# A change to a kernel

A Trainium2 kernel in raw Bass. Each change is traced through the code before it is run; then its result is given, and at the end why.

## The inputs

From the reference program:

~~~python
D_MODEL = 1024
BATCH = 1
SEQ = 512
DEPTH = 1
CHUNK = 64
N_LEFT_CHUNKS = 8
BAND = (N_LEFT_CHUNKS + 1) * CHUNK
ATT_HEADS = 8
ATT_HEAD_DIM = 64
D_ATT = ATT_HEADS * ATT_HEAD_DIM
D_CONV = D_MODEL // 2
CONV_WIDTH = 3
MAX_REL = 128
N_REL = 2 * MAX_REL + 1
EPS = 1e-6
NEG_BIG = -1e30
IN_SIZES = (D_ATT, D_ATT, D_ATT, D_ATT, D_CONV, D_CONV, D_CONV, D_CONV, D_MODEL, D_MODEL)
IN_COLS = sum(IN_SIZES)
IN_SPLITS = tuple(int(s) for s in np.cumsum(IN_SIZES)[:-1])
DEPTH_2 = 2
HEAD_DIM = 128
N_HEADS_A = 4
A_WIDTH = N_HEADS_A * HEAD_DIM
IDX_HEADS = 8
IDX_DIM = 64
IDX_TOPK_MAX = 256
N_HEADS_B = 4
GLA_DK = 64
GLA_DV = 128
GLA_GATE_RANK = 16
GLA_TAU = 16.0
B_WIDTH = N_HEADS_B * GLA_DV
N_HEADS_C = 8
C_WIDTH = N_HEADS_C * HEAD_DIM
SB_QBLOCK = 128
ROPE_THETA = 500000.0
ROPE_FRACTION = 4
D_FF = 4 * D_MODEL
N_EVEN = (DEPTH_2 + 1) // 2
N_ODD = DEPTH_2 // 2
AB_PROJ = sum(AB_SIZES)
_drawn_inputs = setup_inputs
def setup_inputs(seed=0):
    out = dict(first_inputs(seed))
    for name, value in second_inputs(seed + 1).items():
        if name != "x":
            out[name + "_2"] = value
    return out
def setup_inputs(seed=0):
    import zlib
    import numpy as np
    out = dict(_drawn_inputs(seed))
    spreads = {}
    factors = {'rel_bias': 4.642,
     'conv_b': 4.54,
     'gq_a_2': 8.0,
     'gk_a_2': 8.0,
     'b_gate_2': 2.978,
     'g_gla_2': 6.639,
     'gq_c_2': 8.0,
     'gk_c_2': 8.0}
    for name, (base, spread) in spreads.items():
        noise = np.random.default_rng([zlib.crc32(name.encode()), seed]).standard_normal(out[name].shape)
        drawn = base * np.exp(spread * noise) if base else spread * noise
        out[name] = __import__('jax').numpy.asarray(drawn.astype(out[name].dtype))
    for name, factor in factors.items():
        out[name] = (out[name] * factor).astype(out[name].dtype)
    return out
~~~

## The kernel

This version passes the check below. Parts that the changes do not touch are left out, as marked.

~~~python
from contextlib import ExitStack
import numpy as np
import concourse.bass as bass
from concourse import mybir
P = 128
S = 512
D = 1024
KC = D // P
NT = S // P
TW = 256
CH = 64
NCH = S // CH
EPS = 1e-6
# ... lines 14 to 38 left out
OFF = [0, 128, 384, 768]
# ... lines 40 to 51 left out
        self.st = Step(FFN[f], p)
# ... lines 53 to 72 left out
    def tile(self, k):
        return self._at(self.t0 + k, self.nt)
# ... lines 75 to 85 left out
        self.eng, self.sem, self.done, self.k, self.i, self.per = eng, sem, 0, 0, None, 0
# ... lines 87 to 90 left out
        self.done, self.i, self.k = self.done + n * self.per, None, 0
    def step(self, ins):
        ins.then_inc(self.sem, 1)
        if self.i is None:
            self.done += 1
            self.eng.wait_ge(self.sem, self.done)
        else:
            self.k += 1
            self.eng.wait_ge(self.sem, self.i * self.per + (self.done + self.k))
def build(nc, xT, wst, quart_d, par_d, wg_d, rb_d, small_d, mask_d, tab_d, tok_d, gain_d, twice_d, out):
    with ExitStack() as ctx:
# ... lines 102 to 113 left out
        mh, ml, oh, ol = ch, cl, nh, nl
        wide = sb("wide", [P, 16, S])
        tmp = sb("tmp", [P, 8, S])
# ... lines 117 to 125 left out
        ones = sb("ones", [P, P])
# ... lines 127 to 130 left out
        ps = {b: ctx.enter_context(nc.psum_tensor(f"ps_{b}", [P, S], F))
              for b in ("G0", "G1", "C0", "C1", "C2", "AV", "ST", "SX")}
# ... lines 133 to 139 left out
        acc = [fb[:, n, :] for n in range(2)]
# ... lines 141 to 148 left out
        TOK = [tuple(tokn[:, 8 + 20 * n + 4 * j:12 + 20 * n + 4 * j] for j in range(5)) for n in range(2)]
# ... lines 150 to 165 left out
        w_hi, w_lo = sem("w_hi"), sem("w_lo")
        done = {b: sem(f"done_{b}") for b in ps}
# ... lines 168 to 188 left out
        sq_ready, sq_added, sq_used, acc_set = (sem(n) for n in ("sq_ready", "sq_added", "sq_used", "acc_set"))
        masks_set, rt_set = sem("masks_set"), sem("rt_set")
        r_set, carried = sem("r_set"), sem("carried")
        st_x, st_y, st_applied = sem("st_x"), sem("st_y"), sem("st_applied")
# ... lines 193 to 203 left out
        use, count = {}, {}
# ... lines 205 to 221 left out
        MIDWAY = ((), (3, 4), (7, 8), (11, 12), (15, 16), (19, 20, 21))
        AFTER = ((0, 1, 2), (5, 6), (9, 10), (13, 14), (17, 18), (22, 23))
# ... lines 224 to 227 left out
        for b, key in Z:
# ... lines 229 to 275 left out
        for prev, g in ((None, 0), (8, 1), (10, None)):
            book_group(prev, g)
        for prev in (12, 14, 16, 18):
# ... lines 279 to 286 left out
        def ready(eng, key):
            b, n = use[key]
            passed(eng, done[b], n + 1)
        def release(ins, key):
            ins.then_inc(moved[use[key][0]], 1)
# ... lines 292 to 295 left out
        STAT, SQ = {}, {}
        nst = nsq = 0
        for key in ([("norm", 0), ("norm", 2), ("norm", 1)] + [("gla", p, j) for p in range(2) for j in range(2)]
                    + [("norm", 3), ("norm", 4)]
                    + [("qk", n) for n in range(8, 24)] + [("norm", 5)]):
# ... lines 301 to 304 left out
        ADD_OF = {0: 0, 2: 8, 3: 24, 4: 32, 5: 40}
# ... lines 306 to 337 left out
        def _(sp):
# ... lines 339 to 356 left out
            sp.wait_ge(w_lo, 1)
            load_half(0)
            load_half(1)
            sp.wait_ge(w_lo, 2)
# ... lines 361 to 367 left out
            def pair(i):
                for s in range(2):
                    sp.wait_ge(w_lo, i * 2 + (s - 1))
# ... lines 371 to 387 left out
            def load_tile(t):
                sp.wait_ge(w_lo, t - 1)
# ... lines 390 to 392 left out
            def part_loads(pt):
# ... lines 394 to 396 left out
                sp.wait_ge(w_lo, t0 + 3)
                load_quarter(pt, B11, flat(raw[pt.st.slot(0)]))
                sp.wait_ge(w_lo, t0 + 4)
# ... lines 400 to 448 left out
        def _(pe):
            mm = nc.tensor.matmul
            booked = {}
            def take(key):
                b, n = use[key]
                assert booked.get(b, 0) == n, (key, booked.get(b, 0), n)
                booked[b] = n + 1
                passed(pe, moved[b], n)
# ... lines 457 to 461 left out
            def need_tile(st, k):
                pe.wait_ge(w_lo, st.tile(k) + 1)
# ... lines 464 to 467 left out
            def project(st, k, tile, col, xh, xl, chunks=range(KC), xoff=0, each=None, end=False):
# ... lines 469 to 471 left out
                for c in chunks:
                    if each is not None:
# ... lines 474 to 477 left out
            def project_some(st, k, xh, xl, chunks, first, last):
                o = take_block(st, k) if first else ps[f"G{st.bank(k)}"]
                s, col = st.slot(k // 2), k % 2 * P
                for c in chunks:
                    ins = three(o[:], wh[s][:, c, col:col + P], wl[s][:, c, col:col + P], xh[:, c, :], xl[:, c, :],
                                first and c == chunks[0], last and c == chunks[-1])
                if last:
                    give_block(ins, st, k)
            def project_v(st, k, tile, half, xh=mh, xl=ml, each=None, after=None):
                o = take_block(st, k, after)
                s = st.slot(tile)
                for a in range(2):
                    t = 2 * half + a
                    for c in range(KC):
                        if each is not None:
                            each(KC * a + c)
                        last = three(o[:, a * TW:(a + 1) * TW], xh[:, c, t * P:(t + 1) * P],
                                     xl[:, c, t * P:(t + 1) * P], wh[s][:, c, :],
# ... lines 496 to 509 stand in the diff
                mm(ps["ST"][:], ones[:], acc[0], start=True, stop=True)
                for t in range(NT):
                    ins = mm(ps["SX"][:, t:t + 1], acc[0][:, t * P:(t + 1) * P], ones[:, 0:1], start=True, stop=True)
                ins.then_inc(sq_used, 1)
            def token_scales(r):
                take(("rt", 0))
                pe.wait_ge(r_set, 1)
                for t in range(NT):
                    last = mm(bank_of(("rt", 0))[:, t:t + 1], r[:, t * P:(t + 1) * P], ones[:, 0:1], start=True, stop=True)
                last.then_inc(done[use[("rt", 0)][0]], 1)
            def head_stat(key):
                q = SQ[key]
                if key[0] == "qk":
                    n = key[1] - 8
                    if n:
                        pe.wait_ge(st_x, STAT[key])
                    else:
                        pe.wait_ge(st_applied, STAT[key])
                    pe.wait_ge(sq_low, n + 1)
                    mm(ps["ST"][:], ones_r[:], sq_parts[n % 2][0], start=True, stop=False)
                    mm(ps["ST"][:], ones_r[:], sq_parts[n % 2][1], start=False, stop=True).then_inc(sq_used, 1)
                    return
                pe.wait_ge(st_applied, STAT[key])
                pe.wait_ge(sq_ready, q + 1)
                mm(ps["ST"][:], ones[:], sq[:, q % 2, :], start=True, stop=True).then_inc(sq_used, 1)
            def last_gla_stat():
# ... lines 536 to 538 left out
                mm(bank_of(("stat",))[:], ones[:], sq[:, q % 2, :], start=True, stop=True).then_inc(sq_used, 1)
                pe.sem_inc(done[use[("stat",)][0]], 1)
# ... lines 541 to 570 left out
            for b in ps:
                pe.sem_inc(done[b], 1)
# ... lines 573 to 623 left out
            with pe.Fori(0, 4) as i:
                st = Step("mix1", i)
                qs, ks = tmp[:, 0, :], tmp[:, 1, :]
                def block_(k):
                    if k % 2 == 0:
                        need_tile(st, k // 2)
                    project(st, k, k // 2, k % 2 * P, nh, nl)
# ... lines 631 to 656 left out
                def av():
# ... lines 658 to 665 left out
                    ins.then_inc(done["AV"], 1)
# ... lines 667 to 703 left out
            def perm(r, x):
                take(("perm", r))
                stands(pe, Step("index", 0), r)
                mm(ps["SX"][:], small[:, C_P:C_P + P], x, start=True, stop=True).then_inc(done["SX"], 1)
# ... lines 708 to 715 left out
            ins.then_inc(done[use[("kz",)][0]], 1)
            for k in range(4):
# ... lines 718 to 720 left out
                if k == 0:
                    settled(pe, ("kz",))
                    pe.wait_ge(twice_in, 16)
                    for key, x in ((("perm", "key"), twice_swapped), (("twice",), twice)):
                        take(key)
                        mm(bank_of(key)[:], x, wide[64:128, 15, :], start=True, stop=True).then_inc(
# ... lines 727 to 731 left out
                    last.then_inc(done[use[("iw",)][0]], 1)
                else:
                    perm(k - 1, tmp[:, 2 + (k - 1) % 2, :])
            def index_score(n):
# ... lines 736 to 739 left out
                mm(bank_of(("idx", n))[:, 0:w], wide[rows, hh // 2, t * P:(t + 1) * P], wide[rows, 4, 0:w],
                   start=True, stop=True).then_inc(done[use[("idx", n)][0]], 1)
# ... lines 742 to 745 left out
            for p in range(2):
# ... lines 747 to 753 left out
                def inside(*heads):
                    for a in heads:
                        if a:
                            pe.wait_ge(st_applied, STAT[("gla", 0, 1) if p else ("norm", 1)] + 1)
                        take(("gatt", p, a))
                    for t in range(NT):
                        for a in heads:
# ... lines 761 to 763 left out
                            if t == NT - 1:
                                last.then_inc(done[use[key][0]], 1)
                if p:
                    gate_products(p)
                for k in range(6):
# ... lines 769 to 796 left out
                    if k == 4:
# ... lines 798 to 802 left out
                        for c in range(NCH - 1):
# ... lines 804 to 810 left out
                            if c in (2, 3, 5, 6):
                                last.then_inc(done[use[key][0]], 1)
# ... lines 813 to 824 left out
                for c in range(1, NCH):
                    for a in range(2):
# ... lines 827 to 831 left out
                        if c == NCH - 1:
                            last.then_inc(done[use[key][0]], 1)
            def part_block(st, key, chunks):
                s, o = st.slot(1), bank_of(key)
                col = slice(0, P) if key == ("third",) else slice(P, 2 * P)
                for c in chunks:
                    ins = three(o[:], wh[s][:, c, col], wl[s][:, c, col], oh[:, c, :], ol[:, c, :], c == 0, c == KC - 1)
                return ins
            def attention_group(name, g, hd, prev, qk0, need, set_at=0, first_blocks=None, ahead=None):
# ... lines 841 to 844 left out
                def block_(k, tile, col, each=None):
                    if k % 2 == 0:
                        need_tile(st, tile)
                    if k < 4 and name == "stick":
                        project(st, k, tile, col, mh, ml, each=each)
                    else:
                        project_v(st, k, tile, k % 2, each=each, after=k - 2 if name == "stick" and g == 0 else None)
# ... lines 852 to 858 left out
                def upright(g, k):
                    hd, pair = 8 + 2 * g + k // 2, k % 2
                    keys = ("qT", hd), ("kT", hd)
                    if not pair:
                        if hd == 8:
                            pe.wait_ge(st_applied, STAT[("gla", 1, 0)] + 1)
# ... lines 865 to 867 left out
                    for a, key in enumerate(keys):
# ... lines 869 to 871 left out
                        if pair:
                            ins.then_inc(done[use[key][0]], 1)
                    if not pair:
                        ins.then_inc(q_turn, 1)
                def do_av(x, hh):
# ... lines 877 to 888 left out
                    last.then_inc(done[use[("av", hh)][0]], 1)
                def do_scores(x):
                    if name == "dsa":
                        settled(pe, ("qT", prev + x))
                        settled(pe, ("kT", prev + x))
                    else:
                        pe.wait_ge(x_set, set_at - 2 + 2 * x)
                    scores(prev + x, qkbuf[2 * x], qkbuf[2 * x + 1], slice(0, P))
                def do_turns(x):
                    turns(prev + x, need(prev + x))
# ... lines 899 to 901 left out
                if prev is not None:
                    do_scores(0)
                if hd is None:
                    so_, standing, mixed = ahead
                    need_tile(so_, 0)
                    for c in standing[:3]:
                        mixed(c)
                    project_some(so_, 0, oh, ol, standing[:3], True, False)
                    if name == "stick":
                        pe.wait_ge(st_applied, STAT[("qk", 23)] + 1)
                        do_scores(1)
                    for c in standing[3:]:
                        mixed(c)
                    project_some(so_, 0, oh, ol, standing[3:], False, False)
                    if name == "dsa":
                        do_scores(1)
                    c = OUT_CHUNK(prev)
                    def both(c, last):
                        mixed(c)
# ... lines 921 to 928 stand in the diff
                            part_block(so_, key, range(KC // 2))
# ... lines 930 to 939 stand in the diff
                    do_turns(0)
                    project_some(so_, 1, oh, ol, standing[4:], False, False)
                    do_turns(1)
# ... lines 943 to 947 left out
                if name == "dsa":
                    block_(0, 0, 0, None if g else last_stats)
                    if g:
# ... lines 951 to 959 stand in the diff
                    block_(3, 1, P)
                    upright(g, 0)
                    block_(4, 2, 0)
                    upright(g, 1)
                    if prev is not None:
                        do_turns(1)
                    block_(5, 2, P)
# ... lines 967 to 969 left out
                    if prev is not None:
                        do_av(1, prev + 1)
                    return
                if first_blocks is not None:
                    first_blocks()
                    head_stat(("qk", qk0))
                    block_(4, 2, 0, stat_at(8, ("qk", qk0 + 1)))
                    block_(5, 2, P, stat_at(12, ("qk", qk0 + 2)))
                    return
                if name == "stick" and g == 1:
                    block_(0, 0, 0, stat_at(2, ("qk", qk0 - 1)))
# ... lines 981 to 988 stand in the diff
                    block_(1, 0, P)
                    head_stat(("qk", qk0))
                    do_turns(0)
                    block_(2, 1, 0)
                    head_stat(("qk", qk0 + 1))
                    if prev is not None:
                        do_av(0, prev)
                        do_scores(1)
                block_(3, 1, P)
                head_stat(("qk", qk0 + 2))
                block_(4, 2, 0)
                if prev is not None:
                    do_turns(1)
                block_(5, 2, P)
                head_stat(("qk", qk0 + 3))
                if prev is not None:
# ... lines 1005 to 1018 left out
            def rest_of_output(name):
                for k in range(2, 8):
                    st = Step(name, k // 4)
                    if k % 2 == 0:
                        need_tile(st, k % 4 // 2)
# ... lines 1024 to 1030 stand in the diff
            for g in range(2):
                attention_group("dsa", g, 8 + 2 * g, 6 + 2 * g if g else None, 0, softmaxed)
            attention_group("dsa", 2, None, 10, 0, softmaxed,
                            ahead=(Step("outab", 0), [4, 5, 6, 7, 0, 1], mixed0))
            rest_of_output("outab")
            def up_block(pt, k, each=None):
                st, s, col = pt.st, pt.up_slot(k // 2), k % 2 * P
                if k % 2 == 0:
                    need_tile(st, k // 2)
                o = take_block(st, k)
                for c in range(KC):
                    if each is not None:
# ... lines 1043 to 1096 left out
            def layer(f):
                for p in range(4):
# ... lines 1099 to 1118 left out
                    if pt.first:
                        pe.wait_ge(st_applied, STAT[("norm", (3, 5)[f])] + 1)
# ... lines 1121 to 1132 left out
            def first_stick_blocks():
                st, end = Step("stick", 0), Part(0, 3)
                def some(blocks, chunks):
                    for c in chunks:
                        pe.wait_ge(n_lo, 8 * LO_OF[4] + c + 1)
                        for k in blocks:
                            o, s, col = ps[EARLY.get(k, f"G{st.bank(k)}")], st.slot(k // 2), k % 2 * P
                            ins = three(o[:], wh[s][:, c, col:col + P], wl[s][:, c, col:col + P], mh[:, c, :], ml[:, c, :],
                                        c == 0, c == KC - 1)
                            if c == KC - 1:
                                give_block(ins, st, k)
                need_tile(st, 0)
                take_block(st, 0)
                take_block(st, 1)
                some((0, 1), range(2))
                pe.wait_ge(acc_added, end.added(6))
# ... lines 1149 to 1158 stand in the diff
                some((2, 3), range(4, KC))
            layer(0)
            pe.wait_ge(masks_set, 1)
# ... lines 1162 to 1164 left out
            attention_group("stick", 4, None, 18, 0, broken, 16,
                            ahead=(Step("outc", 0), [0, 1, 2, 3, 4, 5], mixed1))
            rest_of_output("outc")
            layer(1)
        @block.scalar
        def _(act):
            A = nc.scalar.activation
            chain = Tally(act, act_step)
            def split(st, k, kb=None):
                kb = 2 * k if kb is None else kb
                s = st.slot(k + 1)
                act.wait_ge(raw_full[s], st.tile_use(k + 1) * 16 + 16)
                passed(act, done["G1"], st.block_use(kb))
                A(wh[s][:], raw[s][:], ACT.Copy).then_inc(w_hi, 1)
# ... lines 1179 to 1191 left out
            def square(key, src):
                q, m = SQ[key], STAT[key]
                after_norm = [k for k in STAT if STAT[k] == m - 1][0][0] == "norm"
                act.wait_ge(sq_used, m if after_norm else m - 1)
                high = key[0] == "qk"
                A(sq_parts[key[1] % 2][0] if high else sq[:, q % 2, :], src, ACT.Square).then_inc(sq_ready, 1)
            def rsqrt(key, root=ROOT):
                y, y2, ms = root
                act.wait_ge(st_x, STAT[key] + 1)
# ... lines 1201 to 1207 left out
            def feed(n, c, odd):
                if not isinstance(c, int):
                    act.sem_inc(carried, 1)
                A(chunk(mh, c), chunk(h, c), ACT.Copy, scale=col_at(GAIN[n], c)).then_inc(n_hi, 1)
                for a in range(2 if n == 2 else 1):
                    j, b = (c * 2 + a, a) if n == 2 else (c, odd)
                    act.wait_ge(sq_added, j + (ADD_OF[n] - 1))
                    if not isinstance(c, int):
                        act.sem_inc(carried, 1)
# ... lines 1217 to 1328 left out
                    split(st, t, 4 * t)
            def out_projection(name, n):
# ... lines 1331 to 1339 stand in the diff
                    with act.Fori(0, 2) as i:
                        part(i)
# ... lines 1342 to 1349 left out
            rsqrt(("norm", 2))
            rsqrt(("norm", 1))
# ... lines 1352 to 1365 left out
            def index_relu(n):
                t, _ = IDX[n]
                w = (t + 1) * P
                ready(act, ("idx", n))
                if n >= 2:
                    act.wait_ge(idx_acc, n - 1)
                A(sq[:, n % 2, 0:w], bank_of(("idx", n))[:, 0:w], ACT.Relu, scale=0.125).then_inc(
                    moved[use[("idx", n)][0]], 1)
            eb, qe, qm, km, kd = (wide[:, n, :] for n in range(8, 13))
            vg = wide[:, 13:15, :].rearrange("p a n -> p (a n)").rearrange("p (t n) -> p t n", t=NT)
            for p in range(2):
# ... lines 1377 to 1380 left out
                ready(act, ("gate", p))
                A(tmp[:, 2, :], ps["SX"][:], ACT.Identity, bias=par[:, BGATE + p:BGATE + p + 1]).then_inc(moved["SX"], 1)
                settled(act, ("gate", p))
                chain.step(A(tmp[:, 3, :], tmp[:, 2, :], ACT.Abs))
                chain.step(A(tmp[:, 3, :], tmp[:, 3, :], ACT.Exp, scale=-1.0))
# ... lines 1386 to 1392 stand in the diff
                    if k == 1:
                        act.wait_ge(g_scan, 3 * p + 1)
                        A(eb, tmp[:, 3, :], ACT.Exp, scale=1 / 16).then_inc(g_exp, 1)
                        act.wait_ge(g_scan, 3 * p + 2)
                        A(qm, tmp[:, 2, :], ACT.Exp, scale=1 / 16).then_inc(g_exp, 1)
# ... lines 1398 to 1403 stand in the diff
                    elif k in (2, 3):
                        values_out(wide[:, 11 + k, :], st, k, k - 2)
                    elif k == 4:
                        ready(act, ("turnk", p))
                        A(Sb[:, 0:S], ps["C0"][:], ACT.Copy).then_inc(moved["C0"], 1)
                        if p == 0:
# ... lines 1410 to 1421 stand in the diff
                    act.wait_ge(idx_acc, 24)
                for a in range(2):
                    ready(act, ("gout", p, a))
# ... lines 1425 to 1430 left out
            def attention_group(name, g, hd, prev, qk0, soft):
                st = Step(name, g)
                def evac_qk(n, k):
                    if qk0 + n >= 10:
                        act.wait_ge(st_applied, STAT[("qk", qk0 + n - 2)] + 1)
# ... lines 1436 to 1462 left out
                def raw_block(k):
# ... lines 1464 to 1470 left out
                    ss, whole = TOK[n % 2][0], sq[:, (SQ[("gla", 1, 0)] + n) % 2, :]
# ... lines 1472 to 1494 left out
                so_ = Step("outc", 0)
# ... lines 1496 to 1514 left out
                if soft:
# ... lines 1516 to 1530 left out
                    if g == 0:
                        for a in range(2):
                            act.wait_ge(o_set, a + 1)
                            A(oh[:, 6 + a, :], fb[:, a, :], ACT.Copy).then_inc(o_hi, 1)
# ... lines 1535 to 1612 left out
                if not soft and g == 3:
                    act.wait_ge(raw_full[s], so_.tile_use(1) * 16 + 16)
# ... lines 1615 to 1621 left out
            def layer(f):
# ... lines 1623 to 1710 left out
                act.wait_ge(sq_used, STAT[("norm", 4)])
# ... lines 1712 to 1728 left out
        def _(pool):
            g = nc.gpsimd
            g.memset(ones[:], 1.0).then_inc(consts_set, 1)
            def add_squares(n, c, odd):
                for a in range(2 if n == 2 else 1):
                    j, b = (c * 2 + a, a) if n == 2 else (c, odd)
                    pool.wait_ge(sq_ready, j + (SQ[("norm", n)] + 1))
                    pool.wait_ge(sq_added, j + (ADD_OF[n] - (1 if n == 2 else 0)))
                    g.tensor_tensor(acc[a], acc[a], sq[:, (SQ[("norm", n)] + b) % 2, :], ALU.add).then_inc(sq_added, 1)
            def clear(n):
                pool.wait_ge(sq_used, STAT[("norm", n)])
                for a in range(2 if n == 2 else 1):
                    g.memset(acc[a], 0.0).then_inc(acc_set, 1)
# ... lines 1742 to 1744 left out
            def normalise(rec_at, a):
                pool.wait_ge(s_rec, rec_at)
                pool.sem_inc(pool_step, 1)
# ... lines 1748 to 1773 left out
            def split(st, k):
                s = st.slot(k + 1)
                pool.wait_ge(w_hi, st.tile(k + 1) + 1)
                pool.wait_ge(w_lo, st.tile(k + 1))
                for c in range(KC):
                    ins = g.tensor_tensor(wl[s][:, c, :], raw[s][:, c, :], wh[s][:, c, :].bitcast(F), ALU.subtract)
                ins.then_inc(w_lo, 1)
# ... lines 1781 to 1879 left out
                    g.tensor_tensor(x, x, two_masks, ALU.mult).then_inc(diag_set, 1)
            for n in range(16):
# ... lines 1882 to 1887 stand in the diff
                if n >= 2:
                    pool.wait_ge(sq_used, STAT[("qk", 8 + n)] - 1)
                g.tensor_tensor(lo, whole, hi.bitcast(F), ALU.subtract).then_inc(sq_low, 1)
                if n > 4 and n % 2:
                    only_earlier(10 + n // 2)
            so_ = Step("outc", 0)
            s = so_.slot(1)
            for a, ready_ in enumerate((third_hi, w_hi)):
                pool.wait_ge(ready_, so_.tile(1) + 1 if a else 1)
                if a:
                    pool.wait_ge(w_lo, so_.tile(1))
                for c in range(a * KC // 2, (a + 1) * KC // 2):
                    ins = g.tensor_tensor(wl[s][:, c, :], raw[s][:, c, :], wh[s][:, c, :].bitcast(F), ALU.subtract)
                ins.then_inc(w_lo if a else third_lo, 1)
            only_earlier(18)
            out_squares("outc", 5)
            layer(1)
        @block.vector
        def _(dve):
# ... lines 1907 to 1909 left out
            def split(st, k, kb=None):
                s = st.slot(k + 1)
                dve.wait_ge(w_hi, st.tile(k + 1) + 1)
                v.tensor_tensor(wl[s][:], raw[s][:], wh[s][:].bitcast(F), ALU.subtract).then_inc(w_lo, 1)
            def split_part(st, k, a):
                s, x = st.slot(k + 1), slice(a * KC // 2, (a + 1) * KC // 2)
                dve.wait_ge(w_hi, st.tile(k + 1) + 1)
                ins = tt(wl[s][:, x, :], raw[s][:, x, :], wh[s][:, x, :].bitcast(F), ALU.subtract)
                if a:
                    ins.then_inc(w_lo, 1)
# ... lines 1920 to 1925 left out
            def moved_use(ins, key):
                ins.then_inc(moved[use[key][0]], 1)
# ... lines 1928 to 1931 left out
            stt, ts, tt = v.scalar_tensor_tensor, v.tensor_scalar, v.tensor_tensor
            def newton(key, y, root=ROOT):
                y0, y2, ms = root
                dve.wait_ge(st_y, STAT[key] + 1)
                step(stt(out=y2, in0=y2, scalar=-0.5, in1=ms, op0=ALU.mult, op1=ALU.mult))
                return stt(out=y, in0=y2, scalar=1.5, in1=y0, op0=ALU.add, op1=ALU.mult)
            def mean_square(key, n, eps=None):
                dve.wait_ge(sq_used, STAT[key] + 1)
                if eps is None:
                    last = key == ("gla", 1, 1)
                    return ts(LAST_ROOT[2] if last else tmp[:, 7, :], (bank_of(("stat",)) if last else ps["ST"])[:],
                              1.0 / n, EPS, ALU.mult, ALU.add)
                return stt(out=tmp[:, 7, :], in0=ps["ST"][:], scalar=1.0 / n, in1=eps, op0=ALU.mult, op1=ALU.add)
            def applied():
                v.tensor_copy(cols[:, 13:14], eps_c).then_inc(st_applied, 1)
            def rsqrt(key, n, eps=None, meanwhile=lambda: None):
                mean_square(key, n, eps).then_inc(st_x, 1)
# ... lines 1949 to 1955 left out
            def low(n, c):
                dve.wait_ge(n_hi, c + (8 * LO_OF[n] + 1))
                stt(out=chunk(ml, c), in0=chunk(h, c), scalar=col_at(GAIN[n], c), in1=chunk(mh, c).bitcast(F),
                    op0=ALU.mult, op1=ALU.subtract).then_inc(n_lo, 1)
# ... lines 1960 to 1966 left out
            for b in ps:
                dve.sem_inc(moved[b], 1)
# ... lines 1969 to 1973 left out
            def first_sum(c):
                dve.wait_ge(sq_ready, c + 1)
                if c > 1:
                    dve.wait_ge(sq_added, c)
                tt(acc[0], acc[0] if c > 1 else wide[:, 0, :], wide[:, c, :], ALU.add).then_inc(sq_added, 1)
                if c == 1:
                    dve.wait_ge(sq_added, 1)
                    dve.sem_inc(sq_added, 1)
# ... lines 1982 to 2005 left out
            mean_square(("norm", 0), D).then_inc(st_x, 1)
            newton(("norm", 0), tmp[:, 5, :]).then_inc(r_set, 1)
# ... lines 2008 to 2043 left out
            with dve.Fori(0, 4) as i:
# ... lines 2045 to 2101 left out
                dve.sem_inc(moved["AV"], 1)
            chain.end(4)
            with dve.Fori(0, 2) as i:
                st = Step("join1", i)
                chain.loop(i, 8)
                for t in range(2):
                    for c in range(2):
# ... lines 2109 to 2112 left out
                        if c == 0:
                            split_part(st, t, 0)
# ... lines 2115 to 2119 left out
                        if c == 0:
                            split_part(st, t, 1)
                        step(tt(fb[:, 0, :], fb[:, 0, :], fb[:, 1, :], ALU.add))
                        step(ts(at(nh, 0), fb[:, 0, :], 0.5, None, ALU.mult))
                        stt(out=at(nl, 0), in0=fb[:, 0, :], scalar=0.5, in1=at(nh, 0).bitcast(F), op0=ALU.mult,
                            op1=ALU.subtract).then_inc(y_lo, 1)
                        dve.wait_ge(y_lo, i * 4 + (n + 1))
            chain.end(2)
            def residual(name, n):
# ... lines 2129 to 2137 stand in the diff
                            hk = chunk(h, i * 4 + k)
                            if name == "outc" and t and not whole:
                                key = (("third",), ("fourth",))[c]
                                ready(dve, key)
                                moved_use(tt(hk, hk, bank_of(key)[:], ALU.add), key)
# ... lines 2143 to 2148 stand in the diff
                        part(i)
                else:
                    part(0, False)
# ... lines 2152 to 2158 left out
            def rope_add(r, sin, cos_part, dst):
                ready(dve, ("perm", r))
# ... lines 2161 to 2181 left out
            for k in range(5):
                if k == 2:
                    s = st.slot(2)
# ... lines 2185 to 2206 stand in the diff
                    for a, y in enumerate(final_y):
                        x = slice(a * TW, (a + 1) * TW)
                        last = stt(out=y, in0=y2[:, x], scalar=1.5, in1=y0[:, x], op0=ALU.add, op1=ALU.mult)
                    step(last)
                    applied()
                if k == 1:
                    ready(dve, ("perm", "key"))
                    moved_use(tt(tmp[:, 4, :], ps["SX"][:], tabI[1], ALU.mult), ("perm", "key"))
                    ready(dve, ("twice",))
# ... lines 2216 to 2218 left out
                    ready(dve, ("iw",))
                    moved_use(ts(iw[:].rearrange("p t n -> p (t n)"), bank_of(("iw",))[:, 0:32], 8 ** -0.5, None, ALU.mult),
# ... lines 2221 to 2233 left out
            def index_add(n):
                t, hh = IDX[n]
                w = (t + 1) * P
                settled(dve, ("idx", n))
                acc = idx[:, OFF[t]:OFF[t] + w]
                wcol = iw[:, t, hh:hh + 1]
                if hh == 0:
                    ins = ts(acc, sq[:, n % 2, 0:w], wcol, None, ALU.mult)
                else:
                    ins = stt(out=acc, in0=sq[:, n % 2, 0:w], scalar=wcol, in1=acc, op0=ALU.mult, op1=ALU.add)
                ins.then_inc(idx_acc, 1)
                dve.wait_ge(idx_acc, n + 1)
# ... lines 2246 to 2268 left out
            def head_out(p, a, meanwhile=lambda: None, scaled=lambda: None):
                key = ("gout", p, a)
                if p and a:
                    y = LAST_ROOT[0]
                    step(newton(("gla", 1, 1), y, LAST_ROOT))
                    dve.sem_inc(moved[use[("stat",)][0]], 1)
# ... lines 2275 to 2279 left out
                dve.sem_inc(st_applied, 1)
# ... lines 2281 to 2289 left out
            for p in range(2):
# ... lines 2291 to 2307 left out
                tt(wide[:, 12, :].rearrange("p (c t) -> p c t", t=CH), cum[:, :, 63:64].to_broadcast([P, NCH, CH]),
                   cum, ALU.subtract).then_inc(g_scan, 1)
                if p:
# ... lines 2311 to 2317 stand in the diff
                    if p and k == 1:
                        head_out(0, 1)
                    if k == 4:
                        select(*((2, 0, 0), (0, 0, 0))[p])
                        for c in range(NCH - 1):
                            key, col = state_bank(p, c)
                            ready(dve, key)
# ... lines 2325 to 2335 left out
                        for a in range(2):
                            key = ("gatt", p, a)
                            ready(dve, key)
# ... lines 2339 to 2342 left out
                    if p == 0 and k == 4:
                        for n in AFTER[4]:
                            index_add(n)
# ... lines 2346 to 2351 stand in the diff
                        for n in AFTER[k]:
                            index_add(n)
                    if p == 0 and k in (2, 5):
# ... lines 2355 to 2357 left out
                def meanwhile():
                    if p:
                        mean_square(("gla", 1, 1), P).then_inc(st_x, 1)
# ... lines 2361 to 2363 left out
            step(ts(gq_scaled, par[:, GQC:GQC + 1], P ** -0.5, None, ALU.mult))
            suffix = wide[:, 0:3, :].rearrange("p a n -> p (a n)")[:, 0:1280]
            def attention_group(name, g, hd, prev, qk0, soft):
# ... lines 2367 to 2439 left out
                if hd is None:
                    weights(prev, False)
                    weights(prev + 1, last=prev)
                    if soft:
                        dve.wait_ge(w_lo, TILE0["outab"] + 1)
# ... lines 2445 to 2455 left out
                if not soft and g == 0:
                    dve.wait_ge(sq_used, STAT[("norm", 4)] + 1)
                    ts(TOKEN_ROOT[2], ps["SX"][:, 0:NT], 1.0 / D, EPS, ALU.mult, ALU.add).then_inc(st_x, 1)
                    step(ts(far_eps, ps["ST"][:], EPS / D, EPS * EPS, ALU.mult, ALU.add))
                    applied()
                    newton(("norm", 4), rt, TOKEN_ROOT).then_inc(rt_set, 1)
# ... lines 2462 to 2467 left out
                    tt(wl[s][:, 6:8, :], raw[s][:, 6:8, :], wh[s][:, 6:8, :].bitcast(F), ALU.subtract).then_inc(w_lo, 1)
# ... lines 2469 to 2541 left out
            def layer(f):
                def final_add(c):
                    dve.wait_ge(y_turned, c + 1)
                    tt(h[:, c, :], h[:, c, :], ps[BACK[c]][:], ALU.add).then_inc(h_new, 1)
                    dve.wait_ge(h_new, c + 1)
                for p in range(4):
# ... lines 2548 to 2568 left out
                    for k in range(8):
                        if k % 2 == 0 and k < 6:
                            j = k // 2 + 1
                            dve.wait_ge(w_hi, st.tile(j) + 1)
                            subtract(wh[pt.up_slot(j)][:], wl[pt.up_slot(j)][:], raw[st.slot(j)][:]).then_inc(w_lo, 1)
# ... lines 2574 to 2590 left out
                    if pt.first and not f:
                        v.tensor_copy(ones_r[:], ones[:]).then_inc(masks_set, 1)
# ... lines 2593 to 2639 left out
                    subtract(wh[s][:, 4:8, :], wl[s][:, 4:8, :], raw[t % 2][:, 4:8, :]).then_inc(w_lo, 1)
                    if not pt.last:
                        add_up(6, X, 0, 1)
                final_add(0)
                final_add(1)
                low(4, 0)
# ... lines 2646 to 2657 stand in the diff
                for c in range(4, KC):
                    low(4, c)
                    if c + 2 < KC:
                        final_add(c + 2)
# ... lines 2662 to 2666 left out
            residual("outc", 5)
# ... lines 2668 to 2673 left out
def wide_pair(a):
    return a.reshape(2, KC // 2, P, 2, TW).transpose(1, 3, 2, 0, 4).reshape(D, S)
def weight_stream(x):
    w, parts = x["w_in"][0], []
    Q, K, V, ZA, GB, GC, U, ZC, GA, GG = (512 * n for n in (0, 1, 2, 3, 4, 5, 6, 7, 8, 10))
    parts += [wide_pair(w[:, V:V + 512]), w[:, ZA:ZA + 512], w[:, GA:GA + D]]
# ... lines 2680 to 2707 left out
    whole = tiles(np.concatenate(parts, 1))
    assert whole.shape[0] in (N_TILES, N_TILES - 1), whole.shape
    if whole.shape[0] < N_TILES:
        whole = np.concatenate([whole, np.zeros((1,) + whole.shape[1:], whole.dtype)], 0)
# ... lines 2712 to 2770 left out
~~~

## The check

Each version is built for the chip and then run in the instruction-level simulator with its race detector on. The run must end, and the outputs must be finite and agree with the reference within bounds. A version can fail by a data race, a semaphore race, a deadlock, NaN or inf, wrong values, a read of memory that it has not written, or a refusal by the build. The simulator fills memory that was never written with NaN and refuses most reads of bytes that still belong to an earlier tile. The race detector takes semaphore waits and drains, with what follows from them, as order. Queue order serves between TensorE's matmuls and transposes, except in the row-tile case below; on another engine it does not order a compute instruction's write after an earlier compute instruction's read, whatever the distance. It also counts as data races, when nothing orders them, two engines on one PSUM bank and 32-partition quadrant, reads included; two matmuls from different row tiles of one tiling mode into one bank and quadrant; and two Pool instructions in which different Q7 cores both read or both write the same 16 partitions, the cores being counted from each operand's start partition. A wait on an engine's compute instruction covers its earlier compute instructions. Most reads of SBUF or PSUM bytes last written under another tensor's name are refused, padding included.

## Change 1, to the kernel above

~~~diff
--- before.py
+++ after.py
@@ -496,14 +496,15 @@
                                      wl[s][:, c, :], c == 0, c == KC - 1)
                 give_block(last, st, k)
             def norm_stat(n):
-                pe.wait_ge(sq_added, ADD_OF[n] + (2 * KC if n == 2 else KC))
-                if n == 2:
-                    take(("sum2",))
-                    mm(ps["AV"][:], ones[:], acc[1], start=True, stop=True).then_inc(done["AV"], 1)
-                    pe.sem_inc(sq_used, 1)
+                pe.wait_ge(sq_added, ADD_OF[n] + (2 * KC - 1 if n == 2 else KC))
                 if n:
                     pe.wait_ge(st_applied, STAT[("norm", n)])
                 mm(ps["ST"][:], ones[:], acc[0], start=True, stop=True).then_inc(sq_used, 1)
+                if n == 2:
+                    take(("sum2",))
+                    pe.wait_ge(sq_added, ADD_OF[n] + 2 * KC)
+                    mm(ps["AV"][:], ones[:], acc[1], start=True, stop=True).then_inc(done["AV"], 1)
+                    pe.sem_inc(sq_used, 1)
             def norm_and_token_stat(n):
                 pe.wait_ge(sq_added, ADD_OF[n] + KC)
                 pe.wait_ge(st_applied, STAT[("norm", n)])
@@ -921,8 +922,9 @@
                         for k in range(2):
                             project_some(so_, k, oh, ol, [c], False, last)
                     if name == "stick":
-                        project_some(so_, 1, oh, ol, standing, True, False)
+                        project_some(so_, 1, oh, ol, standing[:4], True, False)
                         do_turns(0)
+                        project_some(so_, 1, oh, ol, standing[4:], False, False)
                         pe.wait_ge(third_lo, 1)
                         for key in (("third",), ("fourth",)):
                             take(key)
@@ -930,10 +932,7 @@
                         do_turns(1)
                         do_av(0, prev)
                         do_av(1, prev + 1)
-                        need_tile(so_, 1)
-                        part_block(so_, ("third",), (4, 5))
                         both(c, False)
-                        part_block(so_, ("fourth",), (4, 5))
                         both(c + 1, True)
                         return
                     project_some(so_, 1, oh, ol, standing[:4], True, False)
@@ -951,9 +950,7 @@
                         upright(0, 2)
                         upright(0, 3)
                     block_(1, 0, P)
-                    if prev is not None:
-                        do_turns(0)
-                    block_(2, 1, 0)
+                    block_(2, 1, 0, (lambda c: do_turns(0) if c == 5 else None) if g else None)
                     if prev is not None:
                         do_av(0, prev)
                         do_scores(1)
@@ -981,8 +978,8 @@
                     block_(1, 0, P)
                     do_turns(0)
                     block_(2, 1, 0, stat_at(3, ("qk", qk0)))
+                    do_scores(1)
                     head_stat(("qk", qk0 + 1))
-                    do_scores(1)
                     do_av(0, prev)
                 else:
                     block_(0, 0, 0)
@@ -1024,7 +1021,7 @@
                     if name == "outc" and k in (2, 3):
                         key = (("third",), ("fourth",))[k - 2]
                         take_block(st, k)
-                        part_block(st, key, (6, 7)).then_inc(done[use[key][0]], 1)
+                        part_block(st, key, range(KC // 2, KC)).then_inc(done[use[key][0]], 1)
                         pe.sem_inc(done[f"G{st.bank(k)}"], 1)
                     else:
                         project(st, k % 4, k % 4 // 2, k % 2 * P, oh, ol)
@@ -1149,10 +1146,9 @@
                 for f in range(4, KC):
                     pe.wait_ge(h_new, f - 3)
                     turn_back(f, BACK[f])
-                some((0, 1), (2,))
                 need_tile(st, 1)
-                some((2, 3), range(3))
-                some((0, 1, 2, 3), (3,))
+                some((2, 3), range(2))
+                some((0, 1, 2, 3), (2, 3))
                 some((0, 1), (4, 5, 6))
                 norm_and_token_stat(4)
                 some((0, 1), (7,))
@@ -1331,9 +1327,10 @@
                 act.wait_ge(sq_used, STAT[("norm", n)])
                 def part(i, whole=True):
                     st = Step(name, i)
+                    tile_at = {(0 if whole else -1): 0, (2 if whole or name != "outc" else 1): 1}
                     for k in range(4):
-                        if k == 2 or whole and k == 0:
-                            split(st, k // 2)
+                        if k in tile_at:
+                            split(st, tile_at[k], 2 * tile_at[k])
                         stands(act, st, k)
                         feed(n, i * 4 + k, k % 2)
                 if name == "out1":
@@ -1386,7 +1383,7 @@
                 A(tmp[:, 3, :], tmp[:, 3, :], ACT.Ln, bias=1.0).then_inc(g_log, 1)
                 for k in range(6):
                     if p == 0:
-                        for n in MIDWAY[k]:
+                        for n in MIDWAY[k][2 if k == 5 else 0:]:
                             index_relu(n)
                     if k == 4:
                         split(st, 2)
@@ -1398,6 +1395,8 @@
                         A(km, tmp[:, 2, :], ACT.Exp, scale=-1 / 16).then_inc(g_exp, 1)
                         act.wait_ge(g_scan, 3 * p + 3)
                         A(kd, kd, ACT.Exp, scale=1 / 16).then_inc(g_exp, 1)
+                        if p == 0:
+                            index_relu(AFTER[1][0])
                         split(st, 1)
                         if p:
                             rsqrt(("gla", 0, 1))
@@ -1410,12 +1409,15 @@
                             for n in AFTER[4]:
                                 index_relu(n)
                         functions(TANH)
+                        if p == 0:
+                            for n in MIDWAY[5][:2]:
+                                index_relu(n)
                         if p:
                             act.wait_ge(st_applied, STAT[("gla", 0, 1)] + 1)
                         stands(act, st, k)
                         A(tmp[:, 5, :], Sb[:, 512:1024], ACT.Tanh, scale=0.5).then_inc(g_silu, 1)
                     if p == 0 and k != 4:
-                        for n in AFTER[k]:
+                        for n in AFTER[k][1 if k == 1 else 0:]:
                             index_relu(n)
                 split(Step("dsa", 0) if p else Step("gla", 1), 0)
                 if p == 0:
@@ -1882,6 +1884,8 @@
                 st, q = Step("stick", n // 4), SQ[("qk", 8 + n)]
                 whole, (hi, lo) = sq[:, q % 2, :], sq_parts[n % 2]
                 stands(pool, st, n % 4)
+                if n == 1:
+                    pool.wait_ge(w_lo, st.tile(2) + 1)
                 g.tensor_tensor(whole, tmp[:, n % 2, :], tmp[:, n % 2, :], ALU.mult).then_inc(sq_whole, 1)
                 pool.wait_ge(sq_whole, n + 1)
                 pool.wait_ge(sq_ready, q + 1)
@@ -2129,9 +2133,8 @@
                 def part(i, whole=True):
                     st = Step(name, i)
                     for t in range(2):
-                        if name == "outc" and t and not whole:
-                            dve.wait_ge(w_lo, st.tile(2))
-                        if t or whole:
+                        sooner = name == "outc" and not whole
+                        if whole or t and not sooner:
                             split(st, t)
                         for c in range(2):
                             k = 2 * t + c
@@ -2143,6 +2146,9 @@
                                 dve.sem_inc(moved[f"G{st.bank(k)}"], 1)
                             else:
                                 moved_block(tt(hk, hk, ready_block(st, k), ALU.add), st, k)
+                            if sooner and k == 1:
+                                dve.wait_ge(w_lo, st.tile(2))
+                                split(st, 1)
                             low(n, i * 4 + k)
                 if name == "out1":
                     with dve.Fori(0, 2) as i:
@@ -2185,22 +2191,23 @@
                     dve.wait_ge(w_hi, st.tile(2) + 1)
                     tt(wl[s][:, :, 0:P], raw[s][:, :, 0:P], wh[s][:, :, 0:P].bitcast(F), ALU.subtract).then_inc(w_lo, 1)
                 if k == 0:
-                    split(st, 0)
+                    split_part(st, 0, 0)
+                    dve.wait_ge(sq_used, STAT[("norm", 2)] + 1)
+                    step(ts(tmp[:, 4, :], ps["ST"][:], EPS / D, EPS * EPS, ALU.mult, ALU.add))
                     ready(dve, ("sum2",))
-                    dve.wait_ge(sq_used, STAT[("norm", 1)] + 1)
-                    step(ts(tmp[:, 4, :], ps["ST"][:], EPS / D, EPS * EPS, ALU.mult, ALU.add))
                     stt(out=tmp[:, 7, :], in0=ps["AV"][:], scalar=1.0 / D, in1=tmp[:, 4, :], op0=ALU.mult,
                         op1=ALU.add).then_inc(st_x, 1)
+                    split_part(st, 0, 1)
                     newton(("norm", 2), r2).then_inc(r_set, 1)
                     dve.wait_ge(r_set, 2)
                     dve.sem_inc(moved["AV"], 1)
                     dve.sem_inc(st_applied, 1)
-                    mean_square(("norm", 1), D).then_inc(st_x, 1)
                 if k:
                     moved_block(tt(tmp[:, 3 - k % 2, :], ready_block(st, k - 1), r2, ALU.mult), st, k - 1)
                 else:
                     ready(dve, ("kz",))
                     moved_use(tt(wide[:, 15, :], bank_of(("kz",))[:], r2, ALU.mult), ("kz",))
+                    mean_square(("norm", 1), D).then_inc(st_x, 1)
                     y0, y2, ms = ROOT
                     dve.wait_ge(st_y, STAT[("norm", 1)] + 1)
                     step(stt(out=y2, in0=y2, scalar=-0.5, in1=ms, op0=ALU.mult, op1=ALU.mult))
@@ -2311,7 +2318,7 @@
                     select(1, 1, 0)
                 for k in range(6):
                     if p == 0:
-                        for n in MIDWAY[k]:
+                        for n in MIDWAY[k][2 if k == 5 else 0:]:
                             index_add(n)
                     if k < 2 and (k or not p):
                         query_key(k)
@@ -2346,6 +2353,9 @@
                         close_index(2)
                     if k >= 4:
                         moved_block(tt(so[k - 4], ready_block(st, k), r2, ALU.mult), st, k)
+                    if p == 0 and k == 4:
+                        for n in MIDWAY[5][:2]:
+                            index_add(n)
                     if k == 4:
                         silu(p, 0)
                     if p == 0 and k != 4:
@@ -2646,12 +2656,12 @@
                 final_add(2)
                 low(4, 1)
                 add_up(6, X, 0, 1)
-                low(4, 2)
-                final_add(3)
                 dve.wait_ge(second_hi, 1)
                 subtract(wh[1 - s][:, 0:4, :], wl[1 - s][:, 0:4, :], raw[1 - t % 2][:, 0:4, :])
                 dve.wait_ge(w_hi, t + 2)
                 subtract(wh[1 - s][:, 4:8, :], wl[1 - s][:, 4:8, :], raw[1 - t % 2][:, 4:8, :]).then_inc(w_lo, 1)
+                final_add(3)
+                low(4, 2)
                 low(4, 3)
                 final_add(4)
                 final_add(5)
~~~

### Trace

1. Hunks, in order.
- H1 `norm_stat`: for n=2 the ST matmul moves first, waiting `sq_added` one count lower; the AV matmul follows.
- H2, H3 stick tail on PE: block 1's projection is split around `do_turns(0)`; `need_tile(so_, 1)` and two `part_block(..., (4, 5))` go.
- H4 dsa: `do_turns(0)` moves inside `block_(2, ...)`.
- H5: `do_scores(1)` precedes `head_stat`.
- H6 `rest_of_output`: third/fourth take chunks 4..7.
- H7 `first_stick_blocks`: chunk order of blocks 0..3.
- H8 ACT `out_projection`: the outc split moves from k=2 to k=1.
- H9 to H12 ACT: `index_relu` 5, 19, 20 move earlier (`sq`, `idx_acc`).
- H13 Pool: new `w_lo` wait at n=1.
- H14, H15 DVE `residual`: the outc split moves earlier.
- H16 DVE k=0: `split` becomes two `split_part`; ST wait lowered; `mean_square(("norm", 1))` moves later.
- H17, H18 DVE: `index_add` 19, 20 move.
- H19 DVE: `final_add(3)`, `low(4, 2)` follow the subtracts.

2. H1, counts. STAT order: norm0=0, norm2=1, norm1=2. ADD_OF[2]=8. Pool `add_squares` has j=2c+a: acc[0] takes even j, acc[1] odd; add j brings `sq_added` to 9+j. The last acc[0] add is j=14, giving 23 = 8+16-1, the new wait. j=15 gives 24, awaited before the AV matmul. Each add waits `sq_added` ≥ j+7, so j=15 may run beside j=14, but one engine posts both and a wait on its instruction covers earlier ones. Add j=15 writes acc[1] and reads `sq`; the ST matmul reads acc[0]. Disjoint.

3. H1, `sq_used`. Is `pe.sem_inc(sq_used, 1)` ordered with the ST increment? The Trainium skill, "PSUM — Partial Sum Buffer", warns that a sequencer increment is no completion signal: it can fire while an earlier matmul is in flight. New sequence: ST matmul `.then_inc(sq_used, 1)` (intended 1→2), `take(("sum2",))`, `pe.wait_ge(sq_added, 24)`, AV matmul, `pe.sem_inc` (→3). DVE now waits `sq_used` ≥ STAT[norm2]+1 = 2, then reads `ps["ST"]`. Before the change it waited ≥ 3, which needs both increments, so their order was irrelevant. Now value 2 can come from either. Between the ST matmul and the `sem_inc` PE waits on `moved["AV"]` (in `take`) and on Pool's `sq_added`. Pool's add j=15 waits only `sq_ready` and `sq_added`; neither depends on this ST matmul. In printed lines nothing makes PE wait for its own matmul. So the sequencer increment can lift `sq_used` from 1 to 2 while the ST matmul is still running, and DVE's wait at 2 is met by a different increment.

4. Does `take` close step 3? `passed(pe, moved[b], n)` waits for the release of AV's previous use, from the mix1 phase (`dve.sem_inc(moved["AV"], 1)` before join1). That release is earlier than norm 2's sum and cannot follow the ST matmul. The body of `passed` is left out. The other printed PE `sem_inc` sites: `last_gla_stat` increments `done[...]` by sequencer while the data is guarded by `sq_used` from the matmul alone; H6 puts the engine increment on `done[use[key][0]]` and the sequencer one on `done["G.."]`. In those the two kinds sit on separate semaphores; `sq_used` at value 2 now mixes them. The suspicion stands.

5. Consequence. If value 2 comes from the `sem_inc`, `ts(tmp[:, 4, :], ps["ST"][:], ...)` reads ST unordered with the PE write of that bank: a data race downstream of the ambiguous wait. The wait precedes the read.

6. H16, rest. `ready(dve, ("sum2",))` still precedes the `ps["AV"]` read, on `done["AV"]` attached to the matmul. `split_part(st, 0, 0)` carries no increment, part 1 posts `w_lo` once and covers part 0: count unchanged. `mean_square(("norm", 1))` waits `sq_used` ≥ 3, which needs both increments. It writes tmp[:, 7, :] after `dve.wait_ge(r_set, 2)`, which follows `newton`'s reads. ACT's `rsqrt(("norm", 1))` waits `st_x` ≥ 3, now behind `ready(dve, ("kz",))`; whether kz needs ACT work queued after that `rsqrt` lies in omitted lines. kz already depended on `r2` at its consumer only.

7. H2, H3, H6. Block 1: `standing[:4]` with first=True starts at chunk 0; `standing[4:]` = 4, 5 continue without start; `both` finishes. If `do_turns` used the G bank the group would break; its banks are left out, and a G block is held by `take_block`. third/fourth: chunks 0..3, then 4..7 with stop at c=7, eight chunks each. The removed `need_tile(so_, 1)` is replaced by `need_tile(st, k % 4 // 2)` at k=2, tile 1 of outc step 0. `oh`, `ol` chunks 4, 5 were awaited by `mixed(c)`.

8. H8, H14, H15. outc, not whole: `tile_at` = {-1: 0, 1: 1}; ACT splits at k=1 with kb=2·1=2, equal to the old default. It waits `done["G1"]` at `block_use(2)`, guarding `wh[s]` of tile 2+1's slot; the arithmetic of `block_use` is left out. ACT ran `feed` for k=0 first, so DVE's `low(n, 0)` proceeds, adds k=1, then waits `w_lo` and `w_hi`. ACT's split needs `raw_full` and `done["G1"]`, not DVE's later work. One split per engine as before. For other names `whole or t and not sooner` equals `t or whole`.

9. H9 to H12, H17, H18. ACT order stays ascending: 3, 4, 5 (moved inside k=1), 6; 15, 16, 17, 18, 19, 20, then 21, 22, 23. DVE: AFTER[4] = 17, 18, then 19, 20 inside k=4, then 21. `idx_acc` ≥ n-1 still guards `sq[:, n % 2]`. New dependency: ACT's `split(st, 1)` now waits behind relu 5 (`idx_acc` ≥ 4, add 3, in MIDWAY[1] at the head of DVE's k=1). Relu 20 needs add 18, which precedes DVE's `silu(p, 0)`. Relu 19, 20 need PE scores 19, 20, whose place is left out; if they sit before block 5 with only `need_tile` ahead, the w_lo producer's place decides.

10. H7, H19. DVE order: low 0, 1, subtracts (`w_lo`), `final_add(3)`, `low(4, 2)`. PE: `turn_back` f=4..7 needs `h_new` 1..4, so f=7 needs `final_add(3)`, now after the subtracts. Those wait `second_hi` and `w_hi` ≥ t+2 from ACT, whose lines are left out. Blocks 2, 3 start at c=0 and run 0, 1, 2, 3, 4..7; blocks 0, 1 run 0..7, each once. `n_lo` is awaited per chunk.

11. H4, H5, H13. `do_turns(0)` fires once, at c=5, only for g=1 where prev is set; `project_v` calls `each` with 0..15, so 5 occurs once. H13 adds a wait on Pool; the tile-2 `w_lo` must not depend on `sq_low` ≥ 2, and PE's `head_stat(qk0 + 1)` runs inside block 4, after `need_tile` of tile 2. No cycle there.

12. Weighing. The printed lines show one fault: `sq_used` = 2 is reachable by the ST matmul's completion or by `pe.sem_inc`, with no order between them, and DVE now waits at exactly 2. It arises at norm 2, earlier than every other changed region, and is structural on every schedule. The ST read race follows it. Deadlocks in steps 6, 9, 10 rest on omitted lines and come later. The forecast is a semaphore race.

Verdict before the run: it fails with a semaphore race (chance of passing: 35 in 100).

### Result

The version failed with a semaphore race.

~~~text
SemaphoreRace: DVE (I-12054) waits for semaphore $205 sq_used >= 2, which can be met by PE (I-1359) (incremented it to 2) and also by PE (I-1363) (incremented it to 3): on hardware the wait may pass after either.
~~~

## Trying a fix

Steps 3 and 4 of the trace found this fault. The message matches them: PE I-1359 is the `ps["ST"]` matmul of `norm_stat(2)`, which lifts `sq_used` to 2. PE I-1363 is the bare `pe.sem_inc(sq_used, 1)`, to 3. The repair tried here orders I-1363 behind I-1359's increment.

~~~diff
--- before.py
+++ after.py
@@ -505,4 +505,5 @@
                     pe.wait_ge(sq_added, ADD_OF[n] + 2 * KC)
                     mm(ps["AV"][:], ones[:], acc[1], start=True, stop=True).then_inc(done["AV"], 1)
+                    pe.wait_ge(sq_used, STAT[("norm", n)] + 1)
                     pe.sem_inc(sq_used, 1)
             def norm_and_token_stat(n):
~~~

PE now passes 2 only on the ST matmul's completion, and only then posts 3, so DVE's wait at 2 has one source; an increment ordered after the counted one is safe. PE cannot block itself, since that matmul is already issued. A wait at 3 no longer proves the AV matmul done, but DVE has `ready(dve, ("sum2",))` for that. The main risk is a hidden second fault: the later `mean_square(("norm", 1))`, the moved index work or the split behind `index_relu`. Chance of passing: 72 in 100.

The patched version passed the check.

The run confirms that ordering the bare increment after the ST matmul's increment removes the semaphore race, and no second fault showed; the patched version was not run on a chip. The patch cures the fault and keeps all of change 1. It gives up PE's freedom to issue past the `sem_inc` while the ST matmul is still running. The other hunks passed together with it, and none was tested alone.

## Why change 1 failed

The Trainium skill, "PSUM — Partial Sum Buffer", gives the rule: a sequencer instruction waits only for the dispatch of earlier instructions, so its increment can fire before a matmul completes. An increment that a wait did not count is safe when it is ordered after the wait, or after the increments that the wait counted; here it was ordered after neither. The passing kernel mixed the same two increments, but DVE waited for `STAT[("norm", 1)] + 1` = 3, which needs both.

The skill's rule makes it a fault on a chip too: DVE could read `ps["ST"]` during the matmul's write (not run). The waits between the two increments, `take` and `sq_added` at 24, narrow the window but do not depend on the ST matmul.

The trace in hindsight. Step 3 decided it, with counts that hold. Three details are false, none of them touching the verdict. Step 1 gives the `index_relu` edits on ACT four labels, where the diff has three hunks there and 18 in all, not 19. Step 4's list of printed PE `sem_inc` sites leaves out `for b in ps: pe.sem_inc(done[b], 1)`, so the `done` semaphores do receive both kinds of increment. In step 8 the call is `split` with k = 1, which writes `wh[st.slot(2)]`, not the slot of "tile 2+1". Steps 6, 7, 8, 9 and 10 rested partly on left-out lines (kz and `rsqrt`, the banks of `do_turns`, `block_use`, PE's index scores, `second_hi`); step 4 named `passed` as unseen. The patched version keeps all those hunks and passes, so those deadlock and bank doubts are settled for the simulator. The ST read race of step 5 follows from the same wait; the failing run's message does not report it, and the patched version is free of it.

To carry over. When a change lowers a wait on a semaphore that one engine raises both by `.then_inc` on a matmul and by `sem_inc`, list which increments can reach the new value: the sequencer increment can land before the matmul ends, so a value that needs only one of them is safe where the other is ordered after that one or after the wait. The same can hold for any increments of one semaphore that have no order between them.
